# A change to a kernel

A Trainium2 kernel in Tile. Each change is traced through the code before it is run; then its result is given, and at the end why.

## The inputs

From the reference program:

~~~python
D_MODEL = 1024
BATCH = 1
SEQ = 256
DEPTH = 1
GRID_W = 64
CTX_LEN = 256
HEAD_DIM = D_MODEL // 16
A_HEADS = 4
B_HEADS = 4
C_HEADS = 8
A_WIDTH = A_HEADS * HEAD_DIM
B_WIDTH = B_HEADS * HEAD_DIM
C_WIDTH = C_HEADS * HEAD_DIM
MIX_WIDTH = A_WIDTH + B_WIDTH + C_WIDTH
HGRN_CHUNK = 16
HGRN_F_FLOOR = 1e-20
RWKV_W_RANK = 64
RWKV_A_RANK = 64
RWKV_G_RANK = 128
RWKV_LN_EPS = 64e-5
NA_WIN_ROWS = 8
NA_WIN_COLS = 16
NA_COL_BLOCK = 16
NA_KEY_COLS = NA_COL_BLOCK + NA_WIN_COLS
ROPE_THETA = 10000.0
N_GROUPS = 4
EXPERTS_PER_GROUP = 8
TOP_K_IN_GROUP = 2
D_EXPERT = 512
EPS = 1e-6
NEG_INF = -1e30
A_PROJ = 5 * A_WIDTH
B_PROJ = 3 * B_WIDTH + 2 * RWKV_W_RANK + 2 * RWKV_A_RANK + RWKV_G_RANK
C_PROJ = 3 * C_WIDTH
P_TOTAL = A_PROJ + B_PROJ + C_PROJ
kernel_name = 'hybrid_diffusion_trunk'
~~~

The reference program's inputs, by name, type and shape:

~~~text
x: float32 [1, 256, 1024]
c: float32 [1, 1024]
ctx: float32 [1, 256, 1024]
c_ctx: float32 [1024]
norm1_gain: float32 [1, 1024]
norm2_gain: float32 [1, 1024]
w_ada: float32 [1, 1024, 6144]
b_ada: float32 [1, 6144]
w_in: float32 [1, 1024, 3968]
w_out: float32 [1, 1024, 1024]
hgrn_lb_logits: float32 [2, 1, 256]
hgrn_gn_gain: float32 [1, 4, 64]
rwkv_mu: float32 [1, 1152]
rwkv_w0: float32 [1, 2, 256]
rwkv_w_up: float32 [1, 2, 64, 256]
rwkv_a0: float32 [1, 2, 256]
rwkv_a_up: float32 [1, 2, 64, 256]
rwkv_g_up: float32 [1, 128, 256]
rwkv_kk_scale: float32 [1, 256]
rwkv_k_a: float32 [1, 256]
rwkv_r_k: float32 [1, 4, 64]
rwkv_ln_gain: float32 [1, 256]
rwkv_ln_bias: float32 [1, 256]
na_q_gain: float32 [1, 64]
na_k_gain: float32 [1, 64]
na_rpb: float32 [1, 8, 15, 31]
w_router_group: float32 [1, 1024, 4]
b_router_group: float32 [1, 4]
w_router_expert: float32 [1, 1024, 32]
b_router_expert: float32 [1, 32]
w_exp_gate: float32 [1, 4, 8, 1024, 512]
w_exp_up: float32 [1, 4, 8, 1024, 512]
w_exp_down: float32 [1, 4, 8, 512, 1024]
~~~

## The kernel

This version passes the check below. Parts that the changes do not touch are left out, as marked.

~~~python
from contextlib import ExitStack
import math
import numpy as np
import concourse.bass as bass
import concourse.tile as tile
from concourse import mybir
from concourse._compat import with_exitstack
F32 = mybir.dt.float32
F32R = mybir.dt.float32r
U8 = mybir.dt.uint8
I32 = mybir.dt.int32
AF = mybir.ActivationFunctionType
ALU = mybir.AluOpType
AX = mybir.AxisListType
PSUM = bass.MemoryType.PSUM
T = 256
D = 1024
KB = 8
KAPPA = math.exp(-0.5)
HCOLS = 8192
UNIT = 512
NUNIT = 3
GR_SIZE = HCOLS + NUNIT * 2 * UNIT
RING = 3072
SCR = 1536
G_SIZE = 41472
WORK = G_SIZE - RING - SCR
ODD = 3840
PAIR = 6144
MORE = 5120
NPAIR = 16
SLOT = 64
A_Q, A_FF, A_FB, A_I, A_G = 0, 256, 512, 768, 1024
B_R, B_K, B_V, B_WD, B_AD, B_GD = 1280, 1536, 1792, 2048, 2176, 2304
C_Q, C_K, C_V = 2432, 2944, 3456
PP = {}
# ... lines 37 to 42 left out
PPW = _off
CC = {}
# ... lines 45 to 49 left out
CCW = _off
class Region:
    def __init__(self, tile_, lo, hi, ring=True):
        self.tile, self.lo, self.hi, self.at, self.ring = tile_, lo, hi, lo, ring
        self.used, self.freed, self.clock = [], {}, 0
    def gaps(self):
        edges = [self.lo] + [x for u in self.used for x in u] + [self.hi]
        return [(a, b) for a, b in zip(edges[::2], edges[1::2]) if b > a]
# ... lines 58 to 76 left out
    def fits(self, *sizes):
        kept = list(self.used)
        try:
            for n in sizes:
                a = self.find(n)
                if a is None:
                    return False
                self.used.append((a, a + n))
                self.used.sort()
            return True
        finally:
            self.used = kept
    def release(self, a, b):
        self.clock += 1
        for c in range(a // 256, (b + 255) // 256):
            self.freed[c] = self.clock
class Buf:
    def __init__(self, regions, n):
# ... lines 95 to 105 left out
        r.at = a + w
        self.ap = r.tile[:, a:a + n]
    def free(self):
        self.region.used.remove(self.key)
        self.region.release(*self.key)
ENGINES = "VSPED"
LATENCY = dict(V=0.1, S=0.1, P=0.1, E=0.1)
LOG = {}
SLACK = 4
BURST, SHARE = 4, 0.45
SETS = {AF.Sigmoid: 0, AF.Tanh: 0, AF.Exp: 1, AF.Ln: 1}
class Clock:
    TICK = 3.413
    def __init__(self):
        self.at = dict.fromkeys(ENGINES, 0.0)
        self.table = [None, 0.0, 0.0]
        self.array, self.gaps = np.zeros(4), dict(V=[], S=[], P=[])
        self.data, self.busy, self.done, self.on = {}, {}, 0.0, True
    def span(self, ap):
        w = ap.ap[0][0]
        lo = hi = ap.offset % w
        for step, n in ap.ap[1:]:
            lo, hi = lo + min(step * (n - 1), 0), hi + max(step * (n - 1), 0)
        d = self.data.get(ap.tensor.name)
        if d is None:
            d = self.data[ap.tensor.name] = np.zeros((3, w))
        return d[:, lo:hi + 1]
    def written(self, *aps):
        return max(self.span(ap)[0].max() for ap in aps)
    def cost(self, e, f, out, ins, t):
        n = 1
        for x in (ins[0] if f == "tensor_reduce" else out).shape[1:]:
            n *= x
        psum = any(x.space == PSUM for x in (out, *ins))
        small = sum(1 for x in ins if len(x.shape) == 2 and x.shape[1] == 1) if n > 1 else 0
        if e == "V":
# ... lines 142 to 153 left out
    def run(self, e, f, out, ins, func=None):
        t, o, me = self.at["E"] if e == "E" else 0.0, self.span(out), ENGINES.index(e)
        for d, w in ((o, True), *((self.span(x), False) for x in ins)):
            own = d[2] == me
            t = max(t, np.where(own, (d[0] + 0.12) * (e != "E"), d[0] + LATENCY[e]).max())
# ... lines 159 to 184 left out
    def behind(self):
        t = self.at["E"] / self.TICK
        return self.busy.get(int(t), 0) < 4200 * (t - int(t))
    def place(self, e, t, d):
        gaps = self.gaps[e]
        for n, (a, b) in enumerate(gaps):
            s = max(t, a)
            if s + d <= b:
# ... lines 193 to 198 left out
        self.at[e] = s + d
        return s, s + d
    def load(self, out, e):
        d = self.span(out)
        t = d.shape[1] * 512 / 360e3
        d[0], d[2] = max(self.at["D"] if e == "Y" else 0.0, d[:2].max() + 2.0, self.at["E"] + 2.0) + t, 4
        self.at["D"] = d[0].max() if e == "Y" else self.at["D"] + t
class Timed:
    def __init__(self, engine, name, clock):
        self.engine, self.name, self.clock = engine, name, clock
    def __getattr__(self, f):
        call = getattr(self.engine, f)
        def both(*a, **kw):
            aps = [x for x in (*a, *kw.values()) if isinstance(x, bass.AP)]
            i = call(*a, **kw)
            if not self.clock.on:
                return i
            if f == "dma_start":
                if aps[0].space != bass.MemoryType.DRAM:
                    self.clock.load(aps[0], self.name)
                return i
            LOG[getattr(i, 'ins', i).name] = (self.name, *self.clock.run(self.name, f, aps[0], aps[1:], a[2] if f == "activation" else None), f, *[(str(x.dtype), tuple(x.shape)) for x in aps[1:3]])
            return i
        return both
@with_exitstack
def trunk_kernel(ctx: ExitStack, tc: tile.TileContext, t, dbg=None, stop=None):
    nc = tc.nc
    clock = Clock()
    V, S, P, E, Y = (Timed(e, n, clock) for e, n in ((nc.vector, "V"), (nc.scalar, "S"), (nc.gpsimd, "P"), (nc.tensor, "E"),
                                                            (nc.sync, "Y")))
    dbg = dbg or (lambda *a: None)
    big = ctx.enter_context(tc.tile_pool(name="big", bufs=1))
    psp = ctx.enter_context(tc.tile_pool(name="psp", bufs=1, space=PSUM))
    G = big.tile([128, G_SIZE], F32, name="G")
    lvl = big.tile([128, 8, 128], U8, name="lvl")
    nmax = big.tile([128, 1], I32, name="nmax")
    odd = Region(G, 0, ODD, ring=False)
    work = Region(G, ODD, WORK, ring=False)
    scr = Region(G, WORK, WORK + SCR)
    ring = Region(G, WORK + SCR, G_SIZE)
    rpool_cm = tc.tile_pool(name="rpool", bufs=1)
    rpool = rpool_cm.__enter__()
    GR = rpool.tile([128, GR_SIZE], F32R, name="GR")
    rreg = Region(GR, 0, GR_SIZE)
    regions = {"piece": [ring]}
    ordered = tc.manual_schedule(engines={mybir.EngineType.PE})
    ordered.__enter__()
    more, pools = [], [work]
    def buf(n):
        return Buf(([] if n >= 128 else [odd]) + (more if work in pools else []) + pools, n)
    def obuf(n):
        return Buf([odd], n)
    def sbuf(n):
        return Buf([scr], n)
    def rbuf(n):
        return Buf([rreg], n)
    banks = {}
    state = {"next": 0, "held": 0, "limit": 0, "early": None}
    def ps(tag="rw"):
        n = {"pj": 4, "rw": 2, "hg": 2}[tag]
        p = psp.tile([128, 512], F32, name=tag, tag=tag, bufs=n)
        old = banks.setdefault(tag, [])
        if len(old) >= n:
            clock.span(p)[1] = clock.span(old[-n]).max()
        old.append(p)
        return p
    held, run = [None], [0.0, False]
    def mm(out, l, r, start=True, stop=True, **kw):
        follow(E.matmul(out, l, r, start=start, stop=stop, **kw))
    def tp(out, in_):
        follow(E.transpose(out, in_, ident))
    def follow(i):
        i = getattr(i, "ins", i)
        if dense[0]:
            while len(thin) > 1 and thin[1][0] <= now() - SLACK:
                thin.pop(0)
            if thin and thin[0][0] <= now() - SLACK:
                order(i, thin[0][1])
        else:
            thin.append((now(), i))
    thin, dense = [], [False]
    streams, flags = [], set()
    def now():
        return clock.at["E"]
    class Stream:
        def __init__(self, gen, rank, dense=False):
            self.gen, self.rank, self.dense, self.ready, self.block = gen, rank, dense, 0.0, None
            streams.append(self)
    def room(*sizes):
        return lambda: any(r.fits(*sizes) for r in pools)
    def flag(*names):
        return lambda: all(n in flags for n in names)
# ... lines 291 to 330 left out
    def in_set(which, ins):
        i = getattr(ins, "ins", ins)
        if tables["set"] != which:
            if tables["group"]:
                end = tables["group"][-1]
                for o in tables["group"][:-1]:
                    order(end, o)
                tables["last"] = end
            tables["set"], tables["group"] = which, []
        if tables["last"] is not None:
            order(i, tables["last"])
        tables["group"].append(i)
    def order(later, earlier):
        tc.add_manual_dep(later, earlier.name,
                          mybir.DependencyInfo(mybir.DependencyClass.NoSync, mybir.DependencyReason.DATA),
                          reason="function table")
    def sig(out, in_, **kw):
        in_set("sigmoid", S.activation(out, in_, AF.Sigmoid, **kw))
    def tanh(out, in_):
        in_set("sigmoid", S.activation(out, in_, AF.Tanh))
    def exp(out, in_, **kw):
        in_set("exp", S.activation(out, in_, AF.Exp, **kw))
    def ln(out, in_):
        in_set("exp", S.activation(out, in_, AF.Ln))
# ... lines 355 to 361 left out
    S.dma_start(ccb.ap, t["cc"])
    def pp(n):
        return ppb.ap[:, PP[n][0]:PP[n][1]]
    def cc(n):
        return ccb.ap[:, CC[n][0]:CC[n][1]]
    ident, ones = cc("ident"), cc("ones")
# ... lines 368 to 370 left out
    def ada_piece(k, c):
        pieces.append((("ada", k, c), [(t["w_ada"][k * 128:(k + 1) * 128, c * 1024:(c + 1) * 1024], 0)], (2, 512)))
# ... lines 373 to 400 left out
    def pump(limit=None):
        if limit is not None:
            state["limit"] = limit
        while state["next"] < len(pieces):
            key, srcs, shape = pieces[state["next"]]
            n = shape[0] * shape[1]
            if state["held"] + n > state["limit"] or all(r.find(n) is None for r in regions["piece"]):
                return
            b = Buf(regions["piece"], n)
            b.view = b.ap.rearrange("p (k c) -> p k c", k=shape[0])
            for src, o in srcs:
                dst = b.view if len(srcs) == 1 else b.view[:, :, o:o + src.shape[2]]
                Y.dma_start(b.ap if len(src.shape) == 2 else dst, src)
            b.ready = clock.at["D"]
            loaded[key] = b
            state["held"] += n
            state["next"] += 1
    def piece(key):
        return loaded[key].view
    def done(key):
        b = loaded.pop(key)
        b.free()
        state["held"] -= b.n
        pump()
    early = state["early"] = buf(4096)
    regions["piece"].append(Region(early.region.tile, early.key[0], early.key[1]))
    pump(RING + 4096)
    lvb = buf(1024)
    S.dma_start(lvb.ap, t["lvl"])
    P.tensor_copy(lvl.rearrange("p l t -> p (l t)"), lvb.ap)
    lvb.free()
    def newton_rsqrt(v, r, w):
        ln(w, v)
        exp(r, w, scale=-0.5)
        V.tensor_tensor(w, r, r, op=ALU.mult)
        V.tensor_tensor(w, w, v, op=ALU.mult)
        V.tensor_scalar(w, w, -0.5, 1.5, op0=ALU.mult, op1=ALU.add)
        V.tensor_tensor(r, r, w, op=ALU.mult)
# ... lines 439 to 442 left out
    V.memset(scb.ap, 0.0)
    cv = pp("c").rearrange("p (k m) -> p k m", k=8)
    sgc = sm[:, 16:32].rearrange("p (k m) -> p k m", k=8)
    sig(sgc, cv)
# ... lines 447 to 454 left out
    for j, src in ((0, c_tok), (1, x_tok)):
        for i in range(2):
            V.tensor_scalar(src[:, i], src[:, i], sm[:, 12 + 2 * j + i:13 + 2 * j + i], None, op0=ALU.mult)
    ada = {}
    def loaded_piece(*key):
        yield lambda: key in loaded
        yield max(0.0, loaded[key].ready - now())
    def condition(g):
        p = ps("pj")
        for k in range(KB):
            ws = []
            for h in range(2):
                key = ("ada", k, 2 * g + h)
                yield from loaded_piece(*key)
                ws.append(piece(key))
# ... lines 470 to 475 left out
        ada[g] = buf(512)
        S.dma_start(ada[g].ap, t["brow"][:, g])
        V.tensor_tensor(ada[g].ap, p, ada[g].ap, op=ALU.add)
    hTb = buf(4096)
    hT = hTb.ap.rearrange("p (k t) -> p k t", k=8)
    def turn():
        yield
        for k in range(KB):
            p = ps()
            for j, src in ((0, c_tok), (1, x_tok)):
                for i in range(2):
                    tp(p[:, j * 256 + i * 128:j * 256 + i * 128 + 128], src[:, i, k * 128:(k + 1) * 128])
            if k % 2:
                S.activation(hT[:, k], p, AF.Copy)
            else:
                V.tensor_copy(hT[:, k], p)
            yield
# ... lines 493 to 514 left out
    def low_part(k):
        (P if k % 3 == 2 else V).tensor_tensor(hl[:, k], hT[:, k], hh[:, k].bitcast(F32), op=ALU.subtract)
# ... lines 517 to 527 left out
    ALLT, LAT = slice(0, 512), slice(256, 512)
    nunit = [0]
    def project(name, outs):
        for k in range(KB):
# ... lines 532 to 547 left out
            if state["early"] is not None and not regions["piece"][-1].used:
                state["early"].free()
                state["early"] = None
    def blk(i):
        return slice(i * 128, i * 128 + 128)
    def seq(p):
        return p.rearrange("p (s c r) -> p s r c", r=4, c=64)
    def rc_(ap):
        return ap.rearrange("p (s r c) -> p s r c", r=4, c=64)
# ... lines 557 to 567 left out
    def shifted(p, m, dsts):
        n = len(dsts)
        pd = pads[npad[0] % 4]
        npad[0] += 1
        mid = pd[:, 0:n, 1:257]
        S.activation(mid.rearrange("p s (r c) -> p s r c", r=4), seq(p), AF.Copy)
        tmp = sbuf(n * 256)
        P.tensor_tensor(seg(tmp.ap), pd[:, 0:n, 0:256], pd[:, 0:n, 2:258], op=ALU.add)
        for s_, dst in enumerate(dsts):
            V.tensor_scalar(dst, pd[:, s_, 1:257], om[:, m:m + 1], None, op0=ALU.mult)
            V.scalar_tensor_tensor(dst, tmp.ap[:, s_ * 256:(s_ + 1) * 256], hm[:, m:m + 1], dst, op0=ALU.mult, op1=ALU.add)
        tmp.free()
    def runs(ap):
        return [ap[:, s_ * 256:(s_ + 1) * 256] for s_ in range(ap.shape[1] // 256)]
# ... lines 582 to 589 left out
    def quad(name, toks):
        ps_ = [ps("pj") for _ in toks]
        outs = [(p[:, 0:tk.stop - tk.start], tk, blk(i), True) for i, (p, tk) in enumerate(zip(ps_, toks))]
        yield from project(name, outs)
        return [o[0] for o in outs]
# ... lines 595 to 605 left out
        for hp in range(2):
            shifted(p4[hp], 2 + hp, runs(kc[:, hp]))
        for hp in range(2):
# ... lines 609 to 611 left out
        for hp in range(2):
# ... lines 613 to 625 left out
    def mix_rows(k0, n):
        b = buf(n * 256)
        mixb.append(b)
        for k in range(n):
            mix[k0 + k] = b.ap[:, k * 256:(k + 1) * 256]
        return b.ap.rearrange("p (k t) -> p k t", k=n)
    W = [{}, {}]
    HJ = ((0, 0), (1, 1), (0, 1), (1, 0))
    half = lambda i: slice(i * 64, i * 64 + 64)
    B4 = lambda m, n: cc(m)[:, None, :].to_broadcast([128, n, 64])
# ... lines 636 to 650 left out
    def rwkv_decays(d, hp):
        w = W[d]
        sg = w["sg", hp]
        cu, we, wi, rr = buf(512), buf(512), buf(512), buf(256)
        V.tensor_tensor_scan(cu.ap, cc("reset"), sg.ap, 0.0, ALU.mult, ALU.add)
        P.tensor_tensor(we.ap, cu.ap, sg.ap, op=ALU.subtract)
        exp(wi.ap, cu.ap, scale=KAPPA)
        exp(w["wc"][:, hp], cu.ap[:, 63::64], scale=-KAPPA)
        exp(rr.ap, cu.ap[:, 256:512], scale=-KAPPA)
        exp(we.ap, we.ap, scale=-KAPPA)
        w["dec", hp] = cu, we, wi, rr
# ... lines 662 to 664 left out
        for hp in range(2):
# ... lines 666 to 668 left out
        for hp in range(2):
# ... lines 670 to 674 left out
        V.tensor_tensor(kkb.ap, kkb.ap, lnb.ap, op=ALU.mult)
# ... lines 676 to 679 left out
        for hp in range(2):
# ... lines 681 to 696 left out
    def rwkv_chunk(d, hp):
# ... lines 698 to 700 left out
        L = Lb.ap.rearrange("p (d a s) -> p d a s", d=2, a=16)[:, d]
# ... lines 702 to 707 left out
        kt, at, qt = cu, ag, we
        V.tensor_tensor(kt.ap, kd.ap, wi.ap, op=ALU.mult)
        V.tensor_tensor(seg(ag.ap), seg(ag.ap), o(kk[:, hp]), op=ALU.mult)
        V.tensor_tensor(at.ap, ag.ap, wi.ap, op=ALU.mult)
# ... lines 712 to 731 left out
        pl = [ps("hg"), ps("hg")]
# ... lines 733 to 752 left out
        pn = [ps("hg"), ps("hg")]
# ... lines 754 to 768 left out
    def rwkv_inverse():
        L = Lb.ap.rearrange("p (a s) -> p a s", a=32)
        Bb, Xb, tb = buf(1024), buf(1024), buf(512)
        Bi = Bb.ap.rearrange("p (j i) -> p j i", j=32)
        X = Xb.ap.rearrange("p (i j) -> p i j", i=32)
# ... lines 774 to 788 left out
        Z = W[0]["Z"].ap.rearrange("p (a t) -> p a t", a=32)
        XN = XNb.ap.rearrange("p (a j) -> p a j", a=32)
        U = Ub.ap.rearrange("p (a j) -> p a j", a=32)
# ... lines 792 to 827 left out
    def rwkv_solve(d, hp):
        w = W[d]
        vtd, wc = w["vt"], w["wc"]
        Z = W[0]["Z"].ap.rearrange("p (d a t) -> p d a t", d=2, a=16)[:, d]
        A2 = w["A2"].ap.rearrange("p (g c d) -> p g c d", g=2, c=8)
        WB = w["WB"].ap.rearrange("p (g c d) -> p g c d", g=2, c=8)
        ghv = w["rh", hp].ap.rearrange("p (a c) -> p a c", a=8)
        for hf in range(2):
            p = ps("hg")
# ... lines 837 to 846 left out
        pj = [ps(), ps()]
# ... lines 848 to 861 left out
            V.tensor_tensor(A2[:, hp, 2 * f + j:7:2], pv_[:, 0, f:n], B4("eye2", n - f), op=ALU.add)
# ... lines 863 to 866 left out
    def rwkv_states(d, hp):
        w = W[d]
        wc = w["wc"]
        A2 = w["A2"].ap.rearrange("p (g c d) -> p g c d", g=2, c=8)
        WB = w["WB"].ap.rearrange("p (g c d) -> p g c d", g=2, c=8)
        for c in range(1, 7):
            p = ps("hg")
            for h in range(2):
                mm(p[half(h), 0:64], A2[half(h), hp, c], WB[half(h), hp, c - 1])
            V.scalar_tensor_tensor(WB[:, hp, c], p[:, 0:64], wc[:, hp, c:c + 1], WB[:, hp, c], op0=ALU.mult, op1=ALU.add)
            yield
    def rwkv_output(d, hp):
        w = W[d]
        vtd = w["vt"]
        WB = w["WB"].ap.rearrange("p (g c d) -> p g c d", g=2, c=8)
# ... lines 882 to 908 left out
        py = ps()
# ... lines 910 to 918 left out
    def then(gen, name):
        yield from gen
        flags.add(name)
# ... lines 922 to 927 left out
        for hp in range(2):
# ... lines 929 to 933 left out
        for hp in range(2):
            Stream(rwkv_chunk(0, hp), 0.1 + 0.1 * hp)
        yield from rwkv_values(1)
        for hp in range(2):
# ... lines 938 to 959 left out
        for hp in range(2):
# ... lines 961 to 969 left out
    def headsum(src, dst, scale, add):
        p = ps()
        mm(p, cc("bd"), src)
        V.tensor_scalar(dst, p, scale, add, op0=ALU.mult, op1=ALU.add)
    def rsqrt(ap):
        ln(ap, ap)
        exp(ap, ap, scale=-0.5)
    def to_mix(k, a, b):
        m = mix_rows(k, 2)
        for z in range(2):
            V.tensor_tensor(m[:, z].rearrange("p (c r) -> p r c", r=4), a[:, z].rearrange("p (r c) -> p r c", r=4),
                            b[:, z].rearrange("p (r c) -> p r c", r=4), op=ALU.mult)
# ... lines 982 to 985 left out
        for hp in range(2):
# ... lines 987 to 990 left out
        for hp in range(2):
# ... lines 992 to 994 left out
        V.tensor_tensor(yb.ap, yb.ap, t1.ap, op=ALU.subtract)
# ... lines 996 to 1002 left out
        V.tensor_tensor(yb.ap, yb.ap, t2.ap, op=ALU.mult)
        for hp in range(2):
            V.tensor_scalar(y[:, hp], y[:, hp], pp("lng")[:, hp:hp + 1], pp("lnb")[:, hp:hp + 1], op0=ALU.mult, op1=ALU.add)
        V.tensor_tensor(yb.ap, yb.ap, ksb.ap, op=ALU.add)
# ... lines 1007 to 1010 left out
    hg = {}
    def hgrn_project():
        def four(n):
            hg[n] = buf(1024)
            hg[n].v = hg[n].ap.rearrange("p (g t) -> p g t", g=4)
        hg["four"] = four
        one = lambda ap: ap.rearrange("p (r c) -> p r c", r=4)
# ... lines 1018 to 1028 left out
        it = [hg[n].ap.rearrange("p (i c) -> p i c", i=2) for n in ("ic", "il")]
        q = hg["q"].ap.rearrange("p (h t) -> p h t", h=2)
        tmp = [sbuf(512), sbuf(512)]
        for hp in range(2):
            S.activation(rc_(tmp[hp].ap), seq(p4[2 + hp]), AF.Copy)
        for hp in range(2):
            S.activation(rc_(q[:, hp]), seq(p4[hp]), AF.Copy)
        def turn_i():
            yield
            for hp in range(2):
                p = ps("hg")
                for i in range(4):
                    tp(p[:, blk(i)], tmp[hp].ap[:, blk(i)])
                pv_ = p.rearrange("p (s i c) -> p s i c", s=2, i=2)
                for s_ in range(2):
                    S.activation(it[s_][:, :, blk(hp)], pv_[:, s_], AF.Copy)
                tmp[hp].free()
                yield
            flags.add("it")
        Stream(turn_i(), 0.9)
    def gates_a():
        p2 = yield from quad("ga", [LAT] * 2)
        late["gab"], sgb = buf(512), buf(512)
        late["ga"] = late["gab"].ap.rearrange("p (h t) -> p h t", h=2)
        for hp in range(2):
            S.activation(rc_(late["ga"][:, hp]), seq(p2[hp]), AF.Copy)
        sig(sgb.ap, late["gab"].ap)
        P.tensor_tensor(late["gab"].ap, late["gab"].ap, sgb.ap, op=ALU.mult)
        sgb.free()
        flags.add("ga")
    def hgrn():
# ... lines 1060 to 1064 left out
        V.tensor_tensor(lbv, lbv, oml, op=ALU.mult)
        V.tensor_tensor(lbv, lbv, lbv, op=ALU.subtract)
        V.tensor_scalar(oml, lbv, -1.0, 1.0, op0=ALU.mult, op1=ALU.add)
        yield room(1024, 1024, 1024, 512)
        hg["four"]("kc")
        hg["four"]("kl")
        for a, b in (("kc", "fc"), ("kl", "fl")):
            sig(hg[a].ap, hg[b].ap, scale=-1.0)
            sig(hg[b].ap, hg[b].ap)
        for a, b in (("kc", "fc"), ("kl", "fl")):
            for g in range(4):
                V.tensor_scalar(hg[b].v[:, g], hg[b].v[:, g], oml[:, g:g + 1], lbv[:, g:g + 1], op0=ALU.mult, op1=ALU.add)
# ... lines 1077 to 1080 left out
        ex = exb.ap.rearrange("p (g t) -> p g t", g=4)
        one255 = cc("ones")[:, 0:1].to_broadcast([128, 255])
        P.memset(ex[:, 0:2, 255:256], 1.0)
        P.memset(ex[:, 2:4, 0:1], 1.0)
# ... lines 1085 to 1092 left out
        kd_ = buf(512)
        kd2 = kd_.ap.rearrange("p (h t) -> p h t", h=2)
        fl, kl = hg["fl"].v, hg["kl"].v
        P.tensor_tensor(kd2, kl[:, 0:2], kl[:, 2:4], op=ALU.add)
        yield
        yield flag("it")
        it = [hg[n].ap.rearrange("p (i c) -> p i c", i=2) for n in ("ic", "il")]
        q = hg["q"].ap.rearrange("p (h t) -> p h t", h=2)
        yield room(1024, 512, 1024, 512)
        kstb, sbdb = buf(1024), buf(512)
        kst = kstb.ap.rearrange("p (g i c) -> p g i c", g=4, i=2)
        for hf in range(2):
            p = ps("hg")
            for g in range(2):
                for i in range(2):
                    tp(p[:, (2 * g + i) * 128:(2 * g + i) * 128 + 128], ex[:, 2 * hf + g, i * 128:(i + 1) * 128])
            S.activation(kst[:, 2 * hf:2 * hf + 2], p.rearrange("p (g i c) -> p g i c", g=2, i=2), AF.Copy)
        exb.free()
        scd = buf(1024)
        SD = scd.ap.rearrange("p (r i h t) -> p r i h t", r=2, i=2, h=2)
        pp2 = [ps("hg"), ps("hg")]
        for i in range(2):
            for hp in range(2):
                for r in range(2):
                    mm(pp2[r][:, (2 * i + hp) * 128:(2 * i + hp) * 128 + 128], kd2[half(r), hp, blk(i)], q[half(r), hp, blk(i)])
        for r in range(2):
            V.tensor_tensor(SD[:, r].rearrange("p i h t -> p (i h) t"), pp2[r].rearrange("p (a t) -> p a t", a=4),
                            ident[:, None, :].to_broadcast([128, 4, 128]), op=ALU.mult)
        qpb = buf(512)
        QP, QB = qpb.ap.rearrange("p (h t) -> p h t", h=2), q
        KS, KBk = kl[:, 0:2], kl[:, 2:4]
        V.tensor_tensor(QP, q, fl[:, 0:2], op=ALU.mult)
        V.tensor_tensor(QB, q, fl[:, 2:4], op=ALU.mult)
        sbd = sbdb.ap.rearrange("p (g c) -> p g c", g=4)
        P.memset(sbdb.ap, 0.0)
        p = ps("hg")
        for g in range(4):
            for i in range(2):
                mm(p[:, g * 128:(g + 1) * 128], kst[:, g, i], it[0][:, i, (g % 2) * 128:(g % 2) * 128 + 128],
                   start=(i == 0), stop=(i == 1))
        pv_ = p.rearrange("p (g c) -> p g c", g=4)
        for h in range(2):
            S.activation(sbd[half(h), :, half(h)], pv_[half(h), :, half(h)], AF.Copy)
        kstb.free()
        kd_.free()
        hg["ic"].free()
        yield room(512, 512)
        tfb, tbb = buf(512), buf(512)
        tots = [fl[:, 0:2], fl[:, 2:4]]
        yield
        for l in range(8):
            h = 1 << l
            pp2 = [ps("hg"), ps("hg")]
            views = [x.rearrange("p (i h t) -> p i h t", i=2, h=2) for x in pp2]
            for i in range(2):
                for hp in range(2):
                    if l < 7:
                        for z, (kx, qx) in enumerate(((KS, QP), (KBk, QB))):
                            for r in range(2):
                                rhs = qx[half(r), hp, blk(i)].rearrange("p (b u h) -> p b u h", u=2, h=h)[:, :, 1 - z]
                                out_ = views[r][:, i, hp].rearrange("p (b u h) -> p b u h", u=2, h=h)[:, :, 1 - z]
                                mm(out_, kx[half(r), hp, blk(i)], rhs)
                    else:
                        kx, qx = ((KS, QP), (KBk, QB))[i]
                        for r in range(2):
                            mm(views[r][:, i, hp], kx[half(r), hp, blk(i)], qx[half(r), hp, blk(1 - i)])
            nb = 256 // (2 * h)
            for z, (kx, qx) in enumerate(((KS, QP), (KBk, QB))):
                tot = tots[z]
                qv = qx.rearrange("p g (b u h) -> p g b u h", u=2, h=h)
                kv = kx.rearrange("p g (b u h) -> p g b u h", u=2, h=h)
                tv = tot.rearrange("p g (b u) -> p g b u", u=2)
                bs = [128, 2, nb, h]
                if l < 7:
                    V.tensor_tensor(kv[:, :, :, z], kv[:, :, :, z], tv[:, :, :, 1 - z:2 - z].to_broadcast(bs), op=ALU.mult)
                V.tensor_tensor(qv[:, :, :, 1 - z], qv[:, :, :, 1 - z], tv[:, :, :, z:z + 1].to_broadcast(bs), op=ALU.mult)
                if l < 7:
                    nt = (tfb, tbb)[z].ap[:, (l % 2) * 256:(l % 2) * 256 + 2 * nb].rearrange("p (g b) -> p g b", g=2)
                    V.tensor_tensor(nt, tv[:, :, :, 0], tv[:, :, :, 1], op=ALU.mult)
                    tots[z] = nt
            for r in range(2):
                flat = pp2[r].rearrange("p (a t) -> p a t", a=4)
                if l < 7:
                    V.copy_predicated(SD[:, r].rearrange("p i h t -> p (i h) t"),
                                      lvl[:, l][:, None, :].to_broadcast([128, 4, 128]), flat)
                else:
                    S.activation(SO[:, r].rearrange("p i h t -> p (i h) t"), flat, AF.Copy)
            yield
            if l == 6:
                yield room(1024)
                sco = buf(1024)
                SO = sco.ap.rearrange("p (r i h t) -> p r i h t", r=2, i=2, h=2)
        po = ps("hg")
        for hp in range(2):
            pv_ = po[:, hp * 256:(hp + 1) * 256]
            mm(pv_, sbd[:, hp], QP[:, hp], start=True, stop=False)
            mm(pv_, sbd[:, 2 + hp], QB[:, hp], start=False, stop=False)
            for i in range(2):
                for r in range(2):
                    mm(pv_[half(r), blk(i)], it[1][:, i, half(2 * hp + r)], SD[:, r, i, hp], start=False, stop=False)
                for r in range(2):
                    mm(pv_[half(r), blk(1 - i)], it[1][:, i, half(2 * hp + r)], SO[:, r, i, hp], start=False, stop=(i == 1))
        ob, t1 = buf(512), buf(512)
        S.activation(ob.ap, po, AF.Copy)
        S.activation(t1.ap, po, AF.Square)
        for b in (tfb, tbb, scd, sco, sbdb, qpb, hg["fl"], hg["kl"], hg["il"], hg["q"]):
            b.free()
        yield
        headsum(t1.ap, t1.ap, 1.0 / 64, 1e-6)
        rsqrt(t1.ap)
        o3 = ob.ap.rearrange("p (h t) -> p h t", h=2)
        t3 = t1.ap.rearrange("p (h t) -> p h t", h=2)
        for hp in range(2):
            V.scalar_tensor_tensor(o3[:, hp], o3[:, hp], pp("gn")[:, hp:hp + 1], t3[:, hp], op0=ALU.mult, op1=ALU.mult)
        yield flag("ga")
        to_mix(0, o3, late["ga"])
# ... lines 1209 to 1213 left out
    def na_rotations():
        na["rt"] = buf(512)
        rt = na["rt"].ap.rearrange("p (w z i c) -> p w z i c", w=2, z=2, i=2)
        cos, sin = cc("cos").rearrange("p (i c) -> p i c", i=2), cc("sin").rearrange("p (i c) -> p i c", i=2)
        for w, n in ((0, "qg"), (1, "kg")):
            gn_ = pp(n)
            P.tensor_tensor(rt[:, w, 0], cos, gn_[:, None, :].to_broadcast([128, 2, 64]), op=ALU.mult)
            for z in range(2):
                P.tensor_tensor(rt[:, w, 1, :, z * 32:z * 32 + 32], sin[:, :, z * 32:z * 32 + 32],
                                gn_[:, None, (1 - z) * 32:(1 - z) * 32 + 32].to_broadcast([128, 2, 32]), op=ALU.mult)
        return rt
    def normed(xs, w, toks):
# ... lines 1226 to 1229 left out
        for z in range(n):
            sb_ = sbuf(512)
            S.activation(sb_.ap, xs[z].ap, AF.Square)
            V.tensor_reduce(ms[:, 8 * z:8 * z + 8], sb_.ap.rearrange("p (h c) -> p h c", h=8), axis=AX.X, op=ALU.add)
            sb_.free()
        V.tensor_scalar(ms, ms, 1.0 / 64, 1e-6, op0=ALU.mult, op1=ALU.add)
# ... lines 1236 to 1255 left out
            pt = ps("hg")
# ... lines 1257 to 1265 left out
            ps_ = [ps("pj") for i in toks]
# ... lines 1267 to 1294 left out
    def attend(n):
# ... lines 1296 to 1303 left out
        nb = na["nb"].ap.rearrange("p (i h k) -> p i h k", i=2, h=8)
        qT, kT, vn = na["q"], na["k"], na["v"]
        p = [ps("pj"), ps("pj")]
# ... lines 1307 to 1323 left out
        PT = [buf(512), buf(512)]
        for r in range(2):
            pt = ps("pj")
            for z, c0 in enumerate((0, 128, a)):
                tp(pt[:, blk(z)], pb_[r].ap[:, c0:c0 + 128])
            mm(pt[tail, 384:512], pb_[r].ap[:, b:b + 32], ident, tile_position=(0, tail.start))
            S.activation(PT[r].ap[:, 0:384], pt[:, 0:384], AF.Copy)
            V.tensor_copy(PT[r].ap[tail, 384:512], pt[tail, 384:512])
# ... lines 1332 to 1334 left out
        po = ps("hg")
        hs = [half(2 * g + r) for r in range(2)]
        for z, vi in enumerate((0, 1, 2 + t0)):
            for r in range(2):
                mm(po[half(r), 0:128], vn[vi][:, hs[r]], PT[r].ap[:, blk(z)], start=(z == 0), stop=False)
        for r in range(2):
            mm(po[half(r), 0:128], vn[2 + tt_][tail, hs[r]], PT[r].ap[tail, 384:512], start=False, stop=True,
               tile_position=(tail.start, r * 64))
        V.tensor_copy(mix[4 + g][:, tq], po[:, 0:128])
        for r in range(2):
            PT[r].free()
        flags.add(("values", n))
    def attention():
        yield flag("proj", ("normed", 0), ("normed", 1))
        yield
        for n in range(8):
            Stream(attend(n), 2.0 + 0.01 * n)
        yield flag(*[("values", n) for n in range(8)])
        for b in (na["qb"], *na["kb"], *na["vb"], na["nb"], na["rt"]):
            b.free()
    def close_projections():
        rpool_cm.__exit__(None, None, None)
        gpool = ctx.enter_context(tc.tile_pool(name="gpool", bufs=1))
        G2 = gpool.tile([128, GR_SIZE], F32, name="G2")
        more.append(Region(G2, 0, MORE, ring=False))
        regions["piece"] = [ring, Region(G2, MORE, GR_SIZE)]
        pump(RING + GR_SIZE - MORE)
    mod = [None] * 4
    modb = [None] * 4
    def spread(g):
        for n in (2 * g - 2, 2 * g - 1):
            yield room(1024, 1024)
            modb[n] = buf(1024)
            mod[n] = modb[n].ap
            for hf in range(2):
                c = 2 * (n % 2) + hf
                r_ = slice(32 * c, 32 * c + 32)
                p = ps("pj")
                mm(p, cc("sel")[r_], ada[g].ap[r_], tile_position=(32 * c, 0))
                S.activation(mod[n][:, hf * 512:(hf + 1) * 512], p, AF.Copy)
                yield 0.0
        ada[g].free()
    def project_out():
        nonlocal xb, x_tok
        yield room(2048, 1024)
        xb = buf(2048)
        x_tok = xb.ap.rearrange("p (i d) -> p i d", i=2)
        n2b = buf(1024)
        S.dma_start(n2b.ap, t["n2"].to_broadcast([128, 1024]))
        V.scalar_tensor_tensor(mod[2], mod[2], 1.0, n2b.ap, op0=ALU.add, op1=ALU.mult)
        n2b.free()
        S.dma_start(x_tok, t["x"].rearrange("(i p) d -> p i d", p=128))
        yield flag("hgrn")
        yield from out_blocks((0, 1), range(2))
        for i in range(2):
            yield flag(*[("values", 4 * i + g) for g in range(4)])
            yield from out_blocks((4, 5, 6, 7), (i,))
        yield flag("rwkv")
        yield from out_blocks((2, 3), range(2))
    def out_blocks(ks, tiles):
# ... lines 1395 to 1397 left out
        for i in tiles:
            for hf in range(2):
                hs = slice(hf * 512, hf * 512 + 512)
                p = ps("pj")
                for k in ks:
                    mm(p, mix[k][:, i * 128:(i + 1) * 128], piece(("wo", k))[:, 0, hs], start=(k == ks[0]), stop=(k == ks[-1]))
                tmp = sbuf(512)
                V.tensor_tensor(tmp.ap, p, mod[0][:, hs], op=ALU.mult)
                (V if last else P).tensor_tensor(x_tok[:, i, hs], x_tok[:, i, hs], tmp.ap, op=ALU.add)
                tmp.free()
# ... lines 1408 to 1431 left out
    def prefetch():
        yield flag("rwkv", "mods")
        late["h2b"], late["yab"] = buf(2048), buf(2048)
        pools.remove(work)
        hand_over(PAIR)
# ... lines 1437 to 1450 left out
    plog = ps("hg")
# ... lines 1452 to 1463 left out
        for hf in range(2):
# ... lines 1465 to 1478 left out
    def rt_(n):
        a = rtb.ap[:, ro[0]:ro[0] + 2 * n].rearrange("p (i c) -> p i c", i=2)
        ro[0] += 2 * n
        return a
# ... lines 1483 to 1486 left out
    def first_max(x, n, oh):
        m, eq, mi = rt_(1), rt_(n), rt_(1)
        V.tensor_reduce(m, x, axis=AX.X, op=ALU.max)
        V.tensor_tensor(eq, x, m.to_broadcast([128, 2, n]), op=ALU.is_equal)
        V.scalar_tensor_tensor(eq, eq, -64.0, io[:, None, 0:n].to_broadcast([128, 2, n]), op0=ALU.mult, op1=ALU.add)
        V.tensor_reduce(mi, eq, axis=AX.X, op=ALU.min)
        V.tensor_tensor(oh, eq, mi.to_broadcast([128, 2, n]), op=ALU.is_equal)
        return m
# ... lines 1495 to 1498 left out
    V.tensor_tensor(ge, gl, gm.to_broadcast([128, 2, 4]), op=ALU.subtract)
    exp(ge, ge)
    V.tensor_reduce(gw, ge, axis=AX.X, op=ALU.add)
# ... lines 1502 to 1513 left out
    V.tensor_tensor(e2, m2, m1, op=ALU.subtract)
    exp(e2, e2)
    V.tensor_scalar(w1, e2, 1.0, None, op0=ALU.add)
    V.reciprocal(w1, w1)
    V.tensor_tensor(w1, w1, gw, op=ALU.mult)
    V.tensor_tensor(w2, e2, w1, op=ALU.mult)
    s8 = rt_(8)
    V.tensor_tensor(s8, oh1, oh2, op=ALU.add)
    V.tensor_tensor(oh1, oh1, w1.to_broadcast([128, 2, 8]), op=ALU.mult)
    V.tensor_tensor(oh2, oh2, w2.to_broadcast([128, 2, 8]), op=ALU.mult)
    V.tensor_tensor(oh1, oh1, oh2, op=ALU.add)
    comb, selm, rk = rt_(32), rt_(32), rt_(32)
    V.tensor_tensor(v4(comb), be(oh1), bg(ohg), op=ALU.mult)
    V.tensor_tensor(v4(selm), be(s8), bg(ohg), op=ALU.mult)
# ... lines 1528 to 1552 left out
        for half in range(2):
# ... lines 1554 to 1571 left out
            pg[m] = ps("pj")
# ... lines 1573 to 1591 left out
        for half in range(2):
# ... lines 1593 to 1603 left out
        for hf in range(2):
# ... lines 1605 to 1616 left out
    clock.on = False
# ... lines 1618 to 1647 left out
                pg = [ps("pj"), ps("pj")]
# ... lines 1649 to 1674 left out
        for hf in range(2):
# ... lines 1676 to 1679 left out
def _pack(inputs):
    f = {k: np.asarray(v) for k, v in inputs.items()}
    pp = np.zeros((128, PPW), np.float32)
    def put(n, a):
        pp[:, PP[n][0]:PP[n][1]] = a.reshape(128, -1)
    def chan(a, nb):
        return a.reshape(nb, 128).T
    put("n1", chan(f["norm1_gain"][0], 8))
# ... lines 1688 to 1703 left out
    put("kg", np.repeat(f["na_k_gain"][0][None], 128, 0))
    put("wup", f["rwkv_w_up"][0].reshape(128, 256))
    put("aup", f["rwkv_a_up"][0].reshape(128, 256))
    put("gup", f["rwkv_g_up"][0])
    brow = np.zeros((128, 3, 512), np.float32)
    ba = f["b_ada"][0].reshape(3, 4, 512)
    for c in range(4):
        for v in range(2):
            brow[32 * c + v] = ba[:, c]
    cc = np.zeros((128, CCW), np.float32)
    def cput(n, a):
        cc[:, CC[n][0]:CC[n][1]] = a.reshape(128, -1)
    i128 = np.arange(128)
    cput("ident", np.eye(128, dtype=np.float32))
    cput("bd", (i128[:, None] // 64 == i128[None] // 64).astype(np.float32))
    cput("ones", np.ones((128, 128), np.float32))
    s64, t64 = (i128 % 64)[:, None], np.arange(64)[None]
    cput("lo", (t64 < s64).astype(np.float32))
    cput("up", (t64 > s64).astype(np.float32))
    cput("upi", (t64 >= s64).astype(np.float32))
    cput("nupi", -(t64 >= s64).astype(np.float32))
    cput("reset", np.repeat((np.arange(512) % 64 != 0).astype(np.float32)[None], 128, 0))
    cput("eye2", (t64 == s64).astype(np.float32))
    inv = 10000.0 ** (-np.arange(16, dtype=np.float32) / 16)
    tp = np.arange(256)
    pr, pc = (tp % 4).astype(np.float32), (tp // 4).astype(np.float32)
    ang = np.concatenate([pr[:, None] * inv, pc[:, None] * inv], axis=1).astype(np.float32)
    cos, sin = np.cos(ang), np.sin(ang)
    cosf = np.concatenate([cos, cos], axis=1).reshape(2, 128, 64).transpose(1, 0, 2)
    sinf = np.concatenate([-sin, sin], axis=1).reshape(2, 128, 64).transpose(1, 0, 2)
    cput("cos", np.ascontiguousarray(cosf).astype(np.float32))
    cput("sin", np.ascontiguousarray(sinf).astype(np.float32))
    cput("before", (i128[:, None] < i128[None]).astype(np.float32))
    cput("iota", np.repeat(np.arange(64, dtype=np.float32)[None], 128, 0))
    sel = np.repeat((i128 % 32 == 0).astype(np.float32)[:, None], 128, 1)
    cput("sel", sel)
    lv = np.zeros((128, 8, 128), np.float32)
    for l in range(7):
        lv[:, l] = ((i128[:, None] >> l) ^ 1) == (i128[None] >> l)
    lv[:, 7] = np.eye(128)
    order = (tp % 4) * 64 + tp // 4
    rpb = f["na_rpb"][0]
    nb = np.empty((128, 2, 8, 160), np.float32)
    for i in range(2):
        tq = np.arange(128) + 128 * i
        tk = np.arange(160) + 96 * i
        qc, qr, kc, kr = tq // 4, tq % 4, tk // 4, tk % 4
        ws = np.clip(qc - 8, 0, 48)
        win = (kc[None] >= ws[:, None]) & (kc[None] < ws[:, None] + 16)
        ri = kr[None] - qr[:, None] + 7
        ci = np.clip(kc[None] - qc[:, None] + 15, 0, 30)
        nb[:, i] = np.where(win[:, None], rpb[:, ri, ci].transpose(1, 0, 2), np.float32(-1e30))
    return {
        "pp": pp, "cc": cc, "brow": brow, "lvl": lv.reshape(128, 1024), "nabias": nb.reshape(128, 2560),
        "x": f["x"][0][order], "ctx": f["ctx"][0][order], "w_ada": f["w_ada"][0], "w_in": f["w_in"][0], "w_out": f["w_out"][0],
        "n2": f["norm2_gain"],
        "wg": f["w_exp_gate"][0].reshape(32, 1024, 512), "wu": f["w_exp_up"][0].reshape(32, 1024, 512),
        "wd": f["w_exp_down"][0].reshape(32, 512, 1024),
    }
def kernel(**inputs):
    import concourse.bacc as _bacc
    import concourse.tile as _tile
    from concourse.bass_utils import run_bass_kernel_spmd as _run
    nc = _bacc.Bacc("TRN2", target_bir_lowering=False, num_devices=1)
    arrays, aps = {}, {}
    for name, a in _pack(inputs).items():
        a = np.ascontiguousarray(a)
        arrays[f"in_{name}_dram"] = a
        aps[name] = nc.dram_tensor(f"in_{name}_dram", a.shape, mybir.dt.from_np(a.dtype), kind="ExternalInput").ap()
    aps["out"] = nc.dram_tensor("out_0_dram", (256, 1024), F32, kind="ExternalOutput").ap()
    with _tile.TileContext(nc, schedule_with_timeline_sim=True) as tc:
        trunk_kernel(tc, aps)
    r = _run(nc, [arrays], core_ids=[0])
    return np.ascontiguousarray(r.results[0]["out_0_dram"].reshape(64, 4, 1024).transpose(1, 0, 2)).reshape(1, 256, 1024)
~~~

## The check

Each version is built for the chip and then run in the instruction-level simulator with its race detector on. The run must end, and the outputs must be finite and agree with the reference within bounds. A version can fail by a data race, a semaphore race, a deadlock, NaN or inf, wrong values, a read of memory that it has not written, or a refusal by the build. The simulator fills memory that was never written with NaN and refuses most reads of bytes that still belong to an earlier tile. Tile gives a tile its slot at its first write; tiles of one tag take their slots in the order in which the code first writes them, while other ready work may be reordered; a deadlock over slots is found when the kernel is built.

## Change 1, to the kernel above

~~~diff
--- before.py
+++ after.py
@@ -112,7 +112,7 @@
 LATENCY = dict(V=0.1, S=0.1, P=0.1, E=0.1)
 LOG = {}
 SLACK = 4
-BURST, SHARE = 4, 0.45
+BURST, SHARE = 8.0, 0.45
 SETS = {AF.Sigmoid: 0, AF.Tanh: 0, AF.Exp: 1, AF.Ln: 1}
 class Clock:
     TICK = 3.413
@@ -228,9 +228,11 @@
                                                             (nc.sync, "Y")))
     dbg = dbg or (lambda *a: None)
     big = ctx.enter_context(tc.tile_pool(name="big", bufs=1))
+    drp = ctx.enter_context(tc.tile_pool(name="drp", bufs=1, space=bass.MemoryType.DRAM))
+    rows = [drp.tile([4, 512], F32, name=f"rows{g}") for g in range(2)]
     psp = ctx.enter_context(tc.tile_pool(name="psp", bufs=1, space=PSUM))
     G = big.tile([128, G_SIZE], F32, name="G")
-    lvl = big.tile([128, 8, 128], U8, name="lvl")
+    lvl = big.tile([128, 6, 64], U8, name="lvl")
     nmax = big.tile([128, 1], I32, name="nmax")
     odd = Region(G, 0, ODD, ring=False)
     work = Region(G, ODD, WORK, ring=False)
@@ -241,7 +243,7 @@
     GR = rpool.tile([128, GR_SIZE], F32R, name="GR")
     rreg = Region(GR, 0, GR_SIZE)
     regions = {"piece": [ring]}
-    ordered = tc.manual_schedule(engines={mybir.EngineType.PE})
+    ordered = tc.manual_schedule(engines={mybir.EngineType.SP})
     ordered.__enter__()
     more, pools = [], [work]
     def buf(n):
@@ -425,7 +427,7 @@
     early = state["early"] = buf(4096)
     regions["piece"].append(Region(early.region.tile, early.key[0], early.key[1]))
     pump(RING + 4096)
-    lvb = buf(1024)
+    lvb = buf(384)
     S.dma_start(lvb.ap, t["lvl"])
     P.tensor_copy(lvl.rearrange("p l t -> p (l t)"), lvb.ap)
     lvb.free()
@@ -1108,16 +1110,18 @@
                     tp(p[:, (2 * g + i) * 128:(2 * g + i) * 128 + 128], ex[:, 2 * hf + g, i * 128:(i + 1) * 128])
             S.activation(kst[:, 2 * hf:2 * hf + 2], p.rearrange("p (g i c) -> p g i c", g=2, i=2), AF.Copy)
         exb.free()
-        scd = buf(1024)
-        SD = scd.ap.rearrange("p (r i h t) -> p r i h t", r=2, i=2, h=2)
+        scd = [buf(512), buf(1024)]
+        SD = scd[0].ap.rearrange("p (r a t) -> p r a t", r=2, a=4)
+        SB = scd[1].ap.rearrange("p (r a t) -> p r a t", r=2, a=4)
+        sub = lambda i, b: slice(i * 128 + b * 64, i * 128 + b * 64 + 64)
         pp2 = [ps("hg"), ps("hg")]
-        for i in range(2):
-            for hp in range(2):
+        for a in range(4):
+            i, hp = divmod(a, 2)
+            for b in range(2):
                 for r in range(2):
-                    mm(pp2[r][:, (2 * i + hp) * 128:(2 * i + hp) * 128 + 128], kd2[half(r), hp, blk(i)], q[half(r), hp, blk(i)])
+                    mm(pp2[r][half(b), a * 64:a * 64 + 64], kd2[half(r), hp, sub(i, b)], q[half(r), hp, sub(i, b)])
         for r in range(2):
-            V.tensor_tensor(SD[:, r].rearrange("p i h t -> p (i h) t"), pp2[r].rearrange("p (a t) -> p a t", a=4),
-                            ident[:, None, :].to_broadcast([128, 4, 128]), op=ALU.mult)
+            V.tensor_tensor(SD[:, r], pp2[r][:, 0:256].rearrange("p (a t) -> p a t", a=4), B4("eye2", 4), op=ALU.mult)
         qpb = buf(512)
         QP, QB = qpb.ap.rearrange("p (h t) -> p h t", h=2), q
         KS, KBk = kl[:, 0:2], kl[:, 2:4]
@@ -1143,19 +1147,19 @@
         for l in range(8):
             h = 1 << l
             pp2 = [ps("hg"), ps("hg")]
-            views = [x.rearrange("p (i h t) -> p i h t", i=2, h=2) for x in pp2]
-            for i in range(2):
-                for hp in range(2):
-                    if l < 7:
-                        for z, (kx, qx) in enumerate(((KS, QP), (KBk, QB))):
-                            for r in range(2):
-                                rhs = qx[half(r), hp, blk(i)].rearrange("p (b u h) -> p b u h", u=2, h=h)[:, :, 1 - z]
-                                out_ = views[r][:, i, hp].rearrange("p (b u h) -> p b u h", u=2, h=h)[:, :, 1 - z]
-                                mm(out_, kx[half(r), hp, blk(i)], rhs)
-                    else:
-                        kx, qx = ((KS, QP), (KBk, QB))[i]
-                        for r in range(2):
-                            mm(views[r][:, i, hp], kx[half(r), hp, blk(i)], qx[half(r), hp, blk(1 - i)])
+            for a in range(4):
+                i, hp = divmod(a, 2)
+                for z, (kx, qx) in enumerate(((KS, QP), (KBk, QB))):
+                    for r in range(2):
+                        if l < 6:
+                            two = lambda x: x.rearrange("p (b u h) -> p b u h", u=2, h=h)[:, :, 1 - z]
+                            for b in range(2):
+                                mm(two(pp2[r][half(b), a * 64:a * 64 + 64]), kx[half(r), hp, sub(i, b)],
+                                   two(qx[half(r), hp, sub(i, b)]))
+                        elif l == 6:
+                            mm(pp2[r][half(z), a * 64:a * 64 + 64], kx[half(r), hp, sub(i, z)], qx[half(r), hp, sub(i, 1 - z)])
+                        elif z == i:
+                            mm(pp2[r][:, blk(a)], kx[half(r), hp, blk(i)], qx[half(r), hp, blk(1 - i)])
             nb = 256 // (2 * h)
             for z, (kx, qx) in enumerate(((KS, QP), (KBk, QB))):
                 tot = tots[z]
@@ -1171,17 +1175,22 @@
                     V.tensor_tensor(nt, tv[:, :, :, 0], tv[:, :, :, 1], op=ALU.mult)
                     tots[z] = nt
             for r in range(2):
-                flat = pp2[r].rearrange("p (a t) -> p a t", a=4)
-                if l < 7:
-                    V.copy_predicated(SD[:, r].rearrange("p i h t -> p (i h) t"),
-                                      lvl[:, l][:, None, :].to_broadcast([128, 4, 128]), flat)
+                flat = pp2[r][:, 0:512 if l == 7 else 256].rearrange("p (a t) -> p a t", a=4)
+                if l < 6:
+                    V.copy_predicated(SD[:, r], lvl[:, l][:, None, :].to_broadcast([128, 4, 64]), flat)
+                elif l == 6:
+                    for b in range(2):
+                        S.activation(SB[half(b), r, :, half(1 - b)], flat[half(b)], AF.Copy)
                 else:
-                    S.activation(SO[:, r].rearrange("p i h t -> p (i h) t"), flat, AF.Copy)
+                    S.activation(SO[:, r], flat, AF.Copy)
+            if l == 5:
+                for b in range(2):
+                    P.tensor_copy(SB[half(b), :, :, half(b)], SD[half(b)])
             yield
             if l == 6:
                 yield room(1024)
                 sco = buf(1024)
-                SO = sco.ap.rearrange("p (r i h t) -> p r i h t", r=2, i=2, h=2)
+                SO = sco.ap.rearrange("p (r a t) -> p r a t", r=2, a=4)
         po = ps("hg")
         for hp in range(2):
             pv_ = po[:, hp * 256:(hp + 1) * 256]
@@ -1189,13 +1198,13 @@
             mm(pv_, sbd[:, 2 + hp], QB[:, hp], start=False, stop=False)
             for i in range(2):
                 for r in range(2):
-                    mm(pv_[half(r), blk(i)], it[1][:, i, half(2 * hp + r)], SD[:, r, i, hp], start=False, stop=False)
+                    mm(pv_[half(r), blk(i)], it[1][:, i, half(2 * hp + r)], SB[:, r, 2 * i + hp], start=False, stop=False)
                 for r in range(2):
-                    mm(pv_[half(r), blk(1 - i)], it[1][:, i, half(2 * hp + r)], SO[:, r, i, hp], start=False, stop=(i == 1))
+                    mm(pv_[half(r), blk(1 - i)], it[1][:, i, half(2 * hp + r)], SO[:, r, 2 * i + hp], start=False, stop=(i == 1))
         ob, t1 = buf(512), buf(512)
         S.activation(ob.ap, po, AF.Copy)
         S.activation(t1.ap, po, AF.Square)
-        for b in (tfb, tbb, scd, sco, sbdb, qpb, hg["fl"], hg["kl"], hg["il"], hg["q"]):
+        for b in (tfb, tbb, *scd, sco, sbdb, qpb, hg["fl"], hg["kl"], hg["il"], hg["q"]):
             b.free()
         yield
         headsum(t1.ap, t1.ap, 1.0 / 64, 1e-6)
@@ -1362,18 +1371,13 @@
     mod = [None] * 4
     modb = [None] * 4
     def spread(g):
+        Y.dma_start(rows[g - 1], ada[g].ap[0:128:32])
+        ada[g].free()
         for n in (2 * g - 2, 2 * g - 1):
             yield room(1024, 1024)
             modb[n] = buf(1024)
             mod[n] = modb[n].ap
-            for hf in range(2):
-                c = 2 * (n % 2) + hf
-                r_ = slice(32 * c, 32 * c + 32)
-                p = ps("pj")
-                mm(p, cc("sel")[r_], ada[g].ap[r_], tile_position=(32 * c, 0))
-                S.activation(mod[n][:, hf * 512:(hf + 1) * 512], p, AF.Copy)
-                yield 0.0
-        ada[g].free()
+            Y.dma_start(mod[n], rows[g - 1].rearrange("(n c) d -> n (c d)", n=2)[n % 2:n % 2 + 1].to_broadcast([128, 1024]))
     def project_out():
         nonlocal xb, x_tok
         yield room(2048, 1024)
@@ -1737,10 +1741,7 @@
     cput("iota", np.repeat(np.arange(64, dtype=np.float32)[None], 128, 0))
     sel = np.repeat((i128 % 32 == 0).astype(np.float32)[:, None], 128, 1)
     cput("sel", sel)
-    lv = np.zeros((128, 8, 128), np.float32)
-    for l in range(7):
-        lv[:, l] = ((i128[:, None] >> l) ^ 1) == (i128[None] >> l)
-    lv[:, 7] = np.eye(128)
+    lv = np.stack([((s64 >> l) ^ 1) == (t64 >> l) for l in range(6)], axis=1).astype(np.float32)
     order = (tp % 4) * 64 + tp // 4
     rpb = f["na_rpb"][0]
     nb = np.empty((128, 2, 8, 160), np.float32)
@@ -1754,7 +1755,7 @@
         ci = np.clip(kc[None] - qc[:, None] + 15, 0, 30)
         nb[:, i] = np.where(win[:, None], rpb[:, ri, ci].transpose(1, 0, 2), np.float32(-1e30))
     return {
-        "pp": pp, "cc": cc, "brow": brow, "lvl": lv.reshape(128, 1024), "nabias": nb.reshape(128, 2560),
+        "pp": pp, "cc": cc, "brow": brow, "lvl": lv.reshape(128, 384), "nabias": nb.reshape(128, 2560),
         "x": f["x"][0][order], "ctx": f["ctx"][0][order], "w_ada": f["w_ada"][0], "w_in": f["w_in"][0], "w_out": f["w_out"][0],
         "n2": f["norm2_gain"],
         "wg": f["w_exp_gate"][0].reshape(32, 1024, 512), "wu": f["w_exp_up"][0].reshape(32, 1024, 512),
~~~

### Trace

1. The diff, hunk by hunk.
 - `BURST` goes from 4 to 8.0.
 - A DRAM pool `drp` (bufs=1) appears with two tiles, `rows0` and `rows1`, each [4, 512] F32. `lvl` shrinks to [128, 6, 64] U8.
 - `manual_schedule` moves from PE to SP.
 - `lvb` becomes 384 columns.
 - In `hgrn`, `scd` becomes a list of 512 and 1024 columns. `SD` is [128, 2, 4, 64], `SB` is [128, 2, 4, 128], and the seeding matmuls work on 64-blocks of the two "hg" banks `pp2`.
 - The level loop has three forms: l<6, l=6, l=7.
 - Evacuation is masked for l<6 and copied into `SB` for l=6 and `SO` for l=7. A Pool copy moves `SD` into `SB` after l=5.
 - The output matmuls read `SB` and `SO[:, r, 2i+hp]`, and the free list takes `*scd`.
 - `spread` goes through DRAM; its "pj" banks disappear.
 - The host `lv` becomes six levels of 64, reshaped to 384.

2. `BURST`. Its uses are in lines left out, so whether a float suits each of them is not visible. The printed pair `BURST, SHARE = 4, 0.45` shows only a tuning constant. Nothing follows from it.

3. Shape of the mask. `s64` is [128, 1] and `t64` is [1, 64], both integers. Each comparison gives [128, 64], and `np.stack(..., axis=1)` over six gives [128, 6, 64], which is 384 per row. `lvb` is 384, and `lvl.rearrange("p l t -> p (l t)")` is 384. For l=0, row 65 has s=1, so (1^1)=0 and t=0 is set. For l=5, s=40 gives 1^1=0, so t in 0..31 is set. Both agree with sibling blocks within 64. The Pool copy from F32 to U8 has both operands in SBUF. This closes.

4. Space for `scd`. `yield room(1024, 512, 1024, 512)` reserves 3072, but the code now takes 1024, 512, 512, 1024, 512 = 3584. `exb` is freed before `scd = [buf(512), buf(1024)]`, and its view has g=4 by 256, so 1024 columns come back. After `kstb` and `sbdb`, holes for 1024 and 512 remain, plus the 1024 of `exb`. The first 512 can spoil at most one hole. If it takes the 1024 hole, the 1024 goes to the `exb` hole and the last 512 to the remaining one; if it takes the 512 hole, two holes of 1024 remain; if it takes the `exb` hole, the reserved ones remain. The allocation succeeds. The later `yield room(512, 512)` and `room(1024)` wait under 512 more columns of pressure. The total of live buffers cannot be formed, since `find` and the stream list are partly left out.

5. Seeding. For a=3: i, hp = 1, 1. For b=1, r=0 the call is `mm(pp2[0][64:128, 192:256], kd2[0:64, 1, 192:256], q[0:64, 1, 192:256])`. That is K=64, M=64, N=64. The row tile is at 0 and the column tile at 64; starts of 0 and 64 are legal, and they follow from the operands' partitions. Could two row tiles write one bank at once? Row tile r writes only `pp2[r]`, and the two live "hg" tiles are separate banks, so no. All 128 partitions by 256 columns are written before `pp2[r][:, 0:256]` is read, and `B4("eye2", 4)` is [128, 4, 64]. Both V inputs start at partition 0, with one of them in PSUM. Closed.

6. Each matmul has start=True. The Trainium skill's PSUM page says that this clears bits over the bank and the written quadrants, while data outside the output stays. No matmul in `pp2` accumulates, so a cleared bit costs nothing.

7. Levels l=0, 3, 5. For l=0, h=1, 64 columns split as b=32, u=2. z=0 writes the odd columns and z=1 the even ones, so each [64, 64] block is complete after both. For l=3, h=8, b=4. For l=5, h=32, b=1; the slices [:, :, 1-z] give 32 columns on both the output and `qx`. The mask keeps only sibling keys, which lie in the same 64-block for l≤5. `V.copy_predicated(SD[:, r], ...)` has out, mask and data all [128, 4, 64]. Diagonal plus six levels covers 1+1+2+4+8+16+32 = 64 columns.

8. Level l=6. z=0 places keys of sub-block 0 against queries of sub-block 1 on partitions 0..63; z=1 does the reverse on 64..127. Old level 6 selected exactly these: z=0 queries had u=1. The copy `SB[half(b), r, :, half(1 - b)]` puts [64, 4, 64] in the off-diagonal block. The diagonal block comes from `P.tensor_copy(SB[half(b), :, :, half(b)], SD[half(b)])`, emitted after both `copy_predicated` calls at l=5. It is SBUF to SBUF, so Pool may run it. All four quarters of `SB` are written before `po` reads it. No NaN-filled column is left.

9. Level l=7. `elif z == i` picks (KS, QP) for i=0 and (KBk, QB) for i=1, as the removed branch did. `blk(a)` with a=2i+hp equals the old `views[r][:, i, hp]`. `flat` is 512 wide, and `SO` was bound at the end of l=6. `SB[:, r, 2*i+hp]` is [128, 128], as the old `SD[:, r, i, hp]` was. Is q already scaled when level l multiplies? The order of matmuls before the `qv` and `kv` updates is unchanged.

10. `spread`. `Y.dma_start(rows[g - 1], ada[g].ap[0:128:32])` takes partitions 0, 32, 64, 96, shape [4, 512]. The partition step is in dim 0, which the Trainium skill's DMA page names as the place a DMA takes its partition from. The old matmul with `sel` selected row 32c in each block, so the values agree. `rows` viewed as [2, 1024] has row n%2 holding c=2(n%2) and the next c, the two halves of the old loop. For g=1: n=0, 1; for g=2: n=2, 3. `Timed` skips `clock.load` for a DRAM destination and charges it for `mod[n]`.

11. Is the read of `rows` ordered after its write? The DMA page warns that one queue does not order them and only the completion semaphore does. `rows` are pool tiles, so Tile tracks write-then-read and emits that wait. `ada[g].free()` is only Python bookkeeping; a later writer of those columns is a tracked write-after-read. If `mod[n]` lands on them, it also waits through `rows`. The two tiles carry different names. Even if they shared one slot, the later write would wait for the earlier reads, and those do not depend on it.

12. Scheduling. PE is no longer held to program order. Could accumulation groups in one bank interleave, such as `start=(i == 0)` over g in the `sbd` product? Tile gives same-bank TensorE pairs queue order, so the start of g=1 stays behind i=1 of g=0. Could slots deadlock? Take the earliest unissued instruction: its data are ready, and the tiles of its tag are first written in code order, so only older tiles hold slots. In `hgrn` each "hg" pair is written and read between two yields, and `spread` no longer takes "pj". The `order` edges in `in_set` and `follow` run from an earlier instruction to a later one. SP in program order issues `pump` loads after `b.free()` in `done`, hence after the traced readers. No cycle appears in the printed lines; `run_streams` is left out.

13. Weighing. No certain fault was found. The riskiest new access is the `rows` round trip through DRAM; it is closed by Tile's dependency on the pool tile. Next is the release of PE from program order, closed by same-bank queue order and by first writes in tag order. The remaining doubts are `room` waits under the extra 512 columns and the unseen uses of `BURST`. The forecast is a pass.

Verdict before the run: it passes the check (chance of passing: 77 in 100).

### Result

The version passed the check.

## Why change 1 passed

A near version failed with a data race:

~~~text
PsumBankConflict: PSUM bank conflict (core 0): PE WRITE(hg_1084) and the earlier PE WRITE(hg_1084) both use PSUM bank 7, partitions 0-31, and nothing orders them: the earlier instruction is PE instruction #618 and engine PE is only synchronized with PE instructions through #607. PSUM collision: two Tensor Engine matmuls from different row tiles (stationary operands at SBUF partitions 0 and 64, tiling mode 64x64) write the same PSUM bank quadrant (partitions 0-63 and 0-63) without ordering. The PE array runs different row tiles of one tiling mode concurrently; on trn2 this is NRT error 1004 (PSUM_COLLISION) at 4 or more fp32 columns per matmul and silently wrong sums at 1-2 columns.
[cut]
~~~

From that version to this one (the hunks that bear on the fault; 2 others are left out):

~~~diff
--- before.py
+++ after.py
@@ -1109,6 +1111,7 @@
             S.activation(kst[:, 2 * hf:2 * hf + 2], p.rearrange("p (g i c) -> p g i c", g=2, i=2), AF.Copy)
         exb.free()
-        scd = [buf(512), buf(512)]
-        SD, SB = (b.ap.rearrange("p (r a t) -> p r a t", r=2, a=4) for b in scd)
+        scd = [buf(512), buf(1024)]
+        SD = scd[0].ap.rearrange("p (r a t) -> p r a t", r=2, a=4)
+        SB = scd[1].ap.rearrange("p (r a t) -> p r a t", r=2, a=4)
         sub = lambda i, b: slice(i * 128 + b * 64, i * 128 + b * 64 + 64)
         pp2 = [ps("hg"), ps("hg")]
@@ -1176,6 +1179,12 @@
                 if l < 6:
                     V.copy_predicated(SD[:, r], lvl[:, l][:, None, :].to_broadcast([128, 4, 64]), flat)
+                elif l == 6:
+                    for b in range(2):
+                        S.activation(SB[half(b), r, :, half(1 - b)], flat[half(b)], AF.Copy)
                 else:
-                    S.activation((SB if l == 6 else SO)[:, r], flat, AF.Copy)
+                    S.activation(SO[:, r], flat, AF.Copy)
+            if l == 5:
+                for b in range(2):
+                    P.tensor_copy(SB[half(b), :, :, half(b)], SD[half(b)])
             yield
             if l == 6:
@@ -1189,9 +1198,6 @@
             mm(pv_, sbd[:, 2 + hp], QB[:, hp], start=False, stop=False)
             for i in range(2):
-                vi = lambda b, r: it[1][half(b), i, half(2 * hp + r)]
-                for x in range(2):
-                    for b in range(2):
-                        for r in range(2):
-                            mm(pv_[half(r), sub(i, b ^ x)], vi(b, r), (SD, SB)[x][half(b), r, 2 * i + hp], start=False, stop=False)
+                for r in range(2):
+                    mm(pv_[half(r), blk(i)], it[1][:, i, half(2 * hp + r)], SB[:, r, 2 * i + hp], start=False, stop=False)
                 for r in range(2):
                     mm(pv_[half(r), blk(1 - i)], it[1][:, i, half(2 * hp + r)], SO[:, r, 2 * i + hp], start=False, stop=(i == 1))
~~~

The easiest place to break is the bank `po`, which collects every product of the output. The rule, from the Trainium skill's PSUM page and the message alike, is that matmuls from different row tiles of one tiling mode may not write one bank quadrant unless something orders them.

Here `mm(pv_[half(r), blk(i)], it[1][:, i, half(2 * hp + r)], SB[:, r, 2 * i + hp], ...)` contracts over all 128 partitions. Both operands span every row, so no second row tile exists; r only moves the output to another column tile. The widened `SB` allows this: the Pool copy fills its diagonal 64-blocks and the l=6 copies the other two.

The near version contracted 64 rows at a time: `vi = lambda b, r: it[1][half(b), i, half(2 * hp + r)]` against `(SD, SB)[x][half(b), r, 2 * i + hp]`. For r=0, b=0 and b=1 start at SBUF partitions 0 and 64 and both write `pv_[half(0), ...]`, partitions 0-63. That matches the message's 64x64 tiles on `hg_1084`. The message does not name the source lines, so the pair is likely one of these.

The seeding and level matmuls also use 64-row operands in both versions, but row tile r writes only `pp2[r]`, a bank of its own.

On a chip. No chip run of this version is shown, and a pass in the simulator leaves that open.

The trace in hindsight. The forecast was right. Step 5 decided most: it asked whether two row tiles share a bank and closed it for `pp2` with `pp2[r]`. The same question was never put to `po`; step 9 only recorded that `SB[:, r, 2*i+hp]` is [128, 128], which is what removes the second row tile. Step 12 relied on queue order for same-bank TensorE pairs without naming the exception across row tiles, though its own example uses all 128 rows.

The pass settles, in the simulator, the `rows` round trip, the extra 512 columns and the float `BURST`. Step 4's placement rested on `find`, whose body is not printed, and step 12 on `run_streams` and on the unprinted behaviour of `manual_schedule`.

To carry over. When a matmul is split into 64-row contractions, list for each output bank quadrant the start partitions of the operands that write it. Two different row tiles of one tiling mode need separate banks or quadrants, an ordering, or operands brought into one row tile, as in one full 128-row contraction.
